# A change to a kernel

A Trainium2 kernel in raw Bass. Each change is traced through the code before it is run; then its result is given, and at the end why.

## The inputs

From the reference program:

~~~python
D_MODEL = 2048
BATCH = 1
SEQ = 256
DEPTH = 2
DEC_BATCH = 8
DEC_SEQ = 8
PAST_LEN = 2048
PAGE_SIZE = 128
N_META = 16
N_EVEN = (DEPTH + 1) // 2
N_ODD = DEPTH // 2
D_A = D_MODEL // 2
H_A = 8
BS_A = D_A // H_A
CONV_A = 4
C_RG = 8.0
D_B = D_MODEL // 2
H_B = 8
DK_B = D_B // H_B
DV_B = D_B // H_B
CHUNK_B = 64
LB_FLOOR = 1e-30
D_C = D_MODEL // 2
GROUP_C = 16
G_C = D_C // GROUP_C
P_C = 64
D_FF = ((8 * D_MODEL // 3 + 127) // 128) * 128
CONV_F = 3
EPS = 1e-6
EVEN_SPLITS = (D_A, D_A, D_B, D_B, D_B, D_B)
EVEN_SPLIT_IDX = tuple(int(v) for v in np.cumsum(EVEN_SPLITS)[:-1])
kernel_name = "hybrid_rglru_hgrn2_s5_convffn_step"
F32 = jnp.float32
~~~

The reference program's inputs, by name, type and shape:

~~~text
x_prompt: float32 [1, 256, 2048]
x_sample: float32 [8, 8, 2048]
state_a_conv: float32 [1, 8, 3, 1024]
state_a_h: float32 [1, 8, 1024]
state_b_S: float32 [1, 8, 8, 128, 128]
state_c_re: float32 [1, 8, 64, 64]
state_c_im: float32 [1, 8, 64, 64]
state_ffn_conv: float32 [2, 8, 2, 5504]
meta_tokens: float32 [16, 2048]
g_mix: float32 [2, 2048]
w_in_e: float32 [1, 2048, 6144]
conv_a_w: float32 [1, 4, 1024]
conv_a_b: float32 [1, 1024]
w_ra: float32 [1, 8, 128, 128]
b_ra: float32 [1, 8, 128]
w_ia: float32 [1, 8, 128, 128]
b_ia: float32 [1, 8, 128]
lam_a: float32 [1, 1024]
lb_logits: float32 [1, 1024]
gn_b: float32 [1, 1024]
w_out_e: float32 [1, 2048, 2048]
w_in_c: float32 [1, 2048, 1024]
lam_re: float32 [1, 64, 64]
lam_im: float32 [1, 64, 64]
log_dt: float32 [1, 64]
bmat_re: float32 [1, 64, 64, 16]
bmat_im: float32 [1, 64, 64, 16]
cmat_re: float32 [1, 64, 16, 64]
cmat_im: float32 [1, 64, 16, 64]
d_skip: float32 [1, 1024]
w_glu_v: float32 [1, 1024, 2048]
w_glu_g: float32 [1, 1024, 2048]
g_ffn: float32 [2, 2048]
w_up: float32 [2, 2048, 5504]
w_gate: float32 [2, 2048, 5504]
conv_f_w: float32 [2, 3, 5504]
conv_f_b: float32 [2, 5504]
w_down: float32 [2, 5504, 2048]
g_final: float32 [2048]
~~~

## The kernel

This version passes the check below. Parts that the changes do not touch are left out, as marked.

~~~python
import numpy as np
import concourse.bass as bass
from concourse import mybir
from contextlib import ExitStack
F32 = mybir.dt.float32
F32R = mybir.dt.float32r
U32 = mybir.dt.uint32
ALU = mybir.AluOpType
ACT = mybir.ActivationFunctionType
ds = bass.ds
P = 128
D = 2048
DC = D // P
META, SEQ = 16, 256
TP = META + SEQ
NS, LS = 8, 8
T = TP + NS * LS
DA = D // 2
HEADS = DA // P
FFC = 43
# ... lines 21 to 23 left out
RING = 4
TILE_K = 8
TW = TILE_K * P
# ... lines 27 to 29 left out
CH = 16
# ... lines 31 to 35 left out
LEVELS = (0, 1, 2, 4, 8, 16, 32, 64, 128, 256)
# ... lines 37 to 40 left out
DECAYS = {2: (0, 168), 4: (168, 84), 8: (252, 42), 16: (294, 17), 32: (311, 8), 64: (319, 4), 128: (323, 2)}
# ... lines 42 to 57 left out
class Steps:
    def __init__(self, eng, sem):
        self.eng, self.sem, self.base, self.k, self.i, self.per = eng, sem, 0, 0, None, 0
    def then(self, ins):
        ins.then_inc(self.sem, 1)
        self.k += 1
        if self.i is None:
            self.eng.wait_ge(self.sem, self.base + self.k)
        else:
            self.eng.wait_ge(self.sem, self.i * self.per + (self.base + self.k))
# ... lines 68 to 71 left out
    def need(self, k):
        if self.i is None:
            self.eng.wait_ge(self.sem, self.base + k)
        else:
            self.eng.wait_ge(self.sem, self.i * self.per + (self.base + k))
# ... lines 77 to 83 left out
class Phase:
# ... lines 85 to 93 left out
    def bank(self, r):
        return r % self.banks
def plan():
    out, t, g = {}, 0, 0
    rows = [("head", HEADS, 12, 6, 3), ("wout", 8, 4, 2, 2)]
# ... lines 99 to 121 left out
def build(nc, a, o):
    PH, _ = plan()
    ctx = ExitStack()
    with ctx:
        def sb(name, shape, dt=F32):
            return ctx.enter_context(nc.sbuf_tensor(name, shape, dt))
        def sem(name):
            return ctx.enter_context(nc.semaphore(name))
        X = sb("X", [P, DC, T])
        raw = sb("raw", [P, RING, TW])
        wh = sb("wh", [P, RING, TW], F32R)
        wl = sb("wl", [P, RING, TW], F32R)
        prm = sb("prm", [P, PCOLS])
        ident = sb("ident", [P, P])
        ones = sb("ones", [P, P])
        masks = sb("masks", [P, 4])
# ... lines 138 to 146 left out
        def place(name, shape, at, dt=F32):
# ... lines 148 to 153 left out
        def union(at, *items):
            out = []
            for name, shape in items:
                t, at = place(name, shape, at)
                out.append(t)
            return out
        xin, rows = union(at_u, ("xin", [P, 3, D]), ("rows", [P, 9, P]))
        (XA, CT, IG, AA, HH, GA, Q, FZ, V, GB, SB, K, FM, QF, W, OB, TK, TV, TVM, WR, SS, SR, FE, FT, AT, AX, EM, M8) = union(
            at_u, ("XA", [P, 363]), ("CT", [P, 363]), ("IG", [P, T]), ("AA", [P, T]), ("HH", [P, T]), ("GA", [P, T]),
            ("Q", [P, T]), ("FZ", [P, T]), ("V", [P, T]), ("GB", [P, T]), ("SB", [P, T]), ("K", [P, 3 * P]),
            ("FM", [P, T]), ("QF", [P, T]), ("W", [P, T]), ("OB", [P, T]), ("TK", [P, 3, P]), ("TV", [P, 3, P]),
            ("TVM", [P, NS, P]), ("WR", [P, 2, P]), ("SS", [P, NS, P]), ("SR", [P, P]), ("FE", [P, NS]),
            ("FT", [P, 368]), ("AT", [P, T]), ("AX", [P, P + 2 * CH]), ("EM", [P, 339]), ("M8", [P, NS]))
# ... lines 167 to 185 left out
        r5, CN, CX, Bn, BX, B2, io5, zz = union(
            0, ("r5", [PAIRS, 16, P]), ("CN", [P, 2, 8, P5]), ("CX", [P, 2, 8, P]), ("Bn", [P, 2, PAIRS, C5]),
            ("BX", [P, 2, 8, P]), ("B2", [P, 2, PAIRS, C5]), ("io5", [2 * PAIRS, NS, P]), ("zz", [P, 4, PAIRS]))
        GS, VT = union(at_u, ("GS", [P, T]), ("VT", [P, T]))
        yg, yo = union(at_u, ("yg", [P, 2, T]), ("yo", [P, 3, D]))
        wide = [ctx.enter_context(nc.psum_tensor(f"banks{2 * i}", [P, 2, 512], F32)) for i in range(2)]
        bank = [wide[i // 2][:, i % 2, :] for i in range(4)]
        bank += [ctx.enter_context(nc.psum_tensor(f"bank{i}", [P, 512], F32)) for i in range(4, 8)]
# ... lines 194 to 199 stand in the diff
        landed = [sem(f"landed{s}") for s in range(RING)]
        rounded = sem("rounded")
        split = sem("split")
        used = sem("used")
        evac = sem("evac")
        h_hi, h_lo = sem("h_hi"), sem("h_lo")
        act_hi, act_lo = sem("act_hi"), sem("act_lo")
        ssq_added = sem("ssq_added")
        ms_done = sem("ms_done")
# ... lines 209 to 215 stand in the diff
        lam_v, lam_a = sem("lam_v"), sem("lam_a")
        out_dma = sem("out_dma")
        sg, sk, gated = sem("sg"), sem("sk"), sem("gated")
        lv_ready, lv_done, lv_taken = sem("lv_ready"), sem("lv_done"), sem("lv_taken")
        ks_end, tvm, masks_made = sem("ks_end"), sem("tvm"), sem("masks_made")
# ... lines 221 to 226 left out
        wr_in, ss_in, s_out = sem("wr_in"), sem("ss_in"), sem("s_out")
# ... lines 228 to 230 left out
        in5, a5v, a5a, t5, c5, x5, x5a = (sem(n) for n in ("in5", "a5v", "a5a", "t5", "c5", "x5", "x5a"))
        scan5, scan5p, a16, fs_t, fs_c, y5v, y5g = (sem(n) for n in ("scan5", "scan5p", "a16", "fs_t", "fs_c", "y5v", "y5g"))
        local_y, carried, zv_made, zp_made, z_used = (sem(n) for n in ("local_y", "carried", "zv_made", "zp_made", "z_used"))
# ... lines 234 to 239 stand in the diff
            return t[:, ds(c, 1), r, :].rearrange("p a t -> p (a t)")
        def col(name, k=0):
            return prm[:, COL[name] + k:COL[name] + k + 1]
        def dcol(name, i, k=0):
            return prm[:, ds(i + (COL[name] + k), 1)]
        def padded(t, start, pitch):
            return t[:, start:start + NS * pitch].rearrange("p (s w) -> p s w", w=pitch)
        def samples(t):
            return t[:, TP:T].rearrange("p (s w) -> p s w", w=LS)
        def decays(h):
            if h == 1:
                return FM[:, 0:T]
            at, n = DECAYS[h]
# ... lines 253 to 255 left out
        def halves_of(t, h, half):
            return t.rearrange("p (b two w) -> p b two w", two=2, w=h)[:, :, half, :]
        EM_AT = {1: 0, 2: 168, 4: 252, 8: 294, 16: 311, 32: 319, 64: 323}
# ... lines 259 to 263 left out
        def scan_local(eng, st, q0, q1, coef, prod0, prod1, total):
            nq = q1 - q0
            at = lambda v, w: v[:, :, q0:q1, :, ds(w, 1)].rearrange("p r q c a -> p r q (c a)")
# ... lines 267 to 278 left out
            with st.eng.Fori(0, CH - 1) as i:
                st.enter(i, 3)
                step(at(xp5, i), at(xp5, i + 1), PCH)
                st.leave(CH - 1)
        def spread(eng, z, q, states):
            S = states.unsqueeze(3).to_broadcast([P, 2, CH, CH])
            for k, planes in enumerate((TT[:, 1::-1, q, :], TT[:, 2:0:-1, q, :])):
                ins = eng.tensor_tensor(z[:, 2 * k:2 * k + 2, :].rearrange("p k (c w) -> p k c w", w=CH),
                                        planes.unsqueeze(2).to_broadcast([P, 2, CH, CH]), S, ALU.mult)
            return ins
        def place_of(q):
# ... lines 290 to 319 stand in the diff
                            w[k0 * P:(k0 + kn) * P, ds(c, P)].rearrange("(k p) n -> p k n", p=P)) \
# ... lines 321 to 327 stand in the diff
                for j in range(4):
                    load(PH["wout"], i, j, a["w_out_e"][0], 8 * (j % 2), 8, i * (2 * P) + (j // 2) * P)
            def ffn(l):
                for p, (f0, n) in enumerate(PARTS):
                    with e.Fori(0, n) as i:
                        for j in range(4):
                            load(PH[f"up{l}{p}"], i, j, a["w_up" if j < 2 else "w_gate"][l], 8 * (j % 2), 8, i * P + f0 * P)
                    with e.Fori(0, 8) as i:
# ... lines 336 to 347 left out
        def _(e):
            sc = nc.scalar
            def round_tile(ph, i, j):
                e.wait_ge(landed[j % RING], (ph.slot_use(i, j) + 1) * 16)
                e.wait_ge(used, ph.tile(i, j) + 1 + RING)
                sc.activation(wh[:, j % RING, :], raw[:, j % RING, :], ACT.Copy).then_inc(rounded, 1)
            def hi_of_x(ph, i, r, g, c):
                e.wait_ge(evac, ph.group(i, r) + 1 + BANK_CREDIT)
                sc.activation(part(h, c, 0), one(X, c), ACT.Copy, scale=prm[:, ds(c + g, 1)]).then_inc(h_hi, 1)
# ... lines 357 to 379 stand in the diff
                for j in range(12):
# ... lines 381 to 386 stand in the diff
                        sc.activation(K[:, 0:T], FZ[:], ACT.Sigmoid, scale=-1.0).then_inc(sk, 1)
                    if j == 7:
                        e.wait_ge(conv_in, n)
                        sc.activation(CT[:, 0:360], XA[:, 3:363], ACT.Identity, scale=dcol("conv_a_w", i, 24),
                                      bias=dcol("conv_a_b", i)).then_inc(ct, 1)
                    if j == 8:
                        e.wait_ge(vt, n)
                        sc.activation(TV[:, 0:2, :], BO[:, 0:256].rearrange("p (a n) -> p a n", a=2), ACT.Copy)
                        sc.activation(TV[0:80, 2, :], BO[0:80, 256:384], ACT.Copy).then_inc(tv_copied, 1)
# ... lines 396 to 398 left out
                    if j == 10:
                        e.wait_ge(gates, n)
                        sc.activation(RT[:], BM[0][:, 0:T], ACT.Sigmoid, bias=dcol("b_ra", i))
                        sc.activation(IG[:], BM[1][:, 0:T], ACT.Sigmoid, bias=dcol("b_ia", i)).then_inc(gates_read, 1)
                        e.wait_ge(gates_read, n)
                        sc.activation(AA[:], RT[:], ACT.Exp, scale=tiny[:, 0, ds(i, 1)]).then_inc(aa, 1)
                        sc.activation(CT[:, 0:T], RT[:], ACT.Tanh, scale=tiny[:, 0, ds(i, 1)]).then_inc(th, 1)
                    if j == 11:
                        e.wait_ge(t_in, n)
                        sc.activation(RT[:], RT[:], ACT.Sqrt, scale=-1.0).then_inc(mu, 1)
            def end_of(i, j):
                n = i + 1
                if j == 0:
                    e.wait_ge(kt, n)
                    sc.activation(TK[:, 0:2, :], BM[0][:, 0:256].rearrange("p (a n) -> p a n", a=2), ACT.Copy)
                    sc.activation(TK[0:80, 2, :], BM[0][0:80, 256:384], ACT.Copy).then_inc(tk_copied, 1)
                    e.wait_ge(evac, ph.group(i, 5) + 1 + BANK_CREDIT)
                    sc.activation(GA[:], GA[:], ACT.Gelu_apprx_tanh).then_inc(ga, 1)
                if j == 1:
                    e.wait_ge(inter, n + 1)
                    sc.activation(OB[:], BO[:, 0:T], ACT.Copy)
                    sc.activation(W[:], BO[:, 0:T], ACT.Square).then_inc(oo, 1)
                    e.wait_ge(u_ready, n)
                    e.wait_ge(s_out, i * 32 + 16)
                    sc.activation(SR[:], BA[0][:, 0:P], ACT.Copy).then_inc(sr_copied, 1)
                if j == 2:
                    e.wait_ge(oa, n)
                    sc.activation(part(act, i * 2, 0), HH[:], ACT.Copy).then_inc(act_hi, 1)
                if j == 5:
                    e.wait_ge(s_done, n * NS + NS)
# ... lines 429 to 433 left out
                if j == 6:
                    e.wait_ge(ob, n)
                    sc.activation(part(act, i * 2 + 1, 0), OB[:], ACT.Copy).then_inc(act_hi, 1)
# ... lines 437 to 447 left out
            def store_rows(src, parts, dst_p, dst_s):
                for q, r0, n, whose, to in parts:
                    dst = dst_p if whose == "p" else dst_s
                    e.dma_start(dst[to:to + n], src[r0:r0 + n, q, :]).then_inc(out_dma, 16)
            for q in range(3):
                w = (P, 216 - P, 72)[q]
                e.wait_ge(nc_t, q + 1)
                sc.activation(orow[0:w, q, :], BM[q % 2][0:w, 0:P], ACT.Copy).then_inc(nc_c, 1)
# ... lines 456 to 460 left out
            def ffn(l, gnext):
                for q in range(6):
                    w = min(P, 688 - q * P)
                    e.wait_ge(sf_t, l * 6 + q + 1)
                    sc.activation(SF.rearrange("p a f -> p (a f)")[:, q * P:q * P + w], BM[q % 2][:, 0:w], ACT.Copy).then_inc(sf_c, 1)
                norm_root(NORMS[f"up{l}0"])
                for p, (f0, n) in enumerate(PARTS):
                    ph = PH[f"up{l}{p}"]
                    cc = l * FFC + f0
                    with e.Fori(0, n) as i:
                        for j in range(4):
                            round_tile(ph, i, j)
                            if j == 1:
                                e.wait_ge(up_in, i + (cc + 1))
                                sc.activation(CV[:, 0:UPW - 2], UP[:, 2:UPW], ACT.Identity,
                                              scale=dcol("conv_f_w", i, (l * 3 + 2) * FFC + f0),
                                              bias=dcol("conv_f_b", i, l * FFC + f0)).then_inc(cv0, 1)
# ... lines 478 to 480 left out
                            if j == 3:
                                e.wait_ge(prod, i + (cc + 1))
                                sc.activation(part(act, i, 0), AC[:], ACT.Copy).then_inc(act_hi, 1)
# ... lines 484 to 491 left out
                for q in range(7):
                    w = min(P, 774 - q * P)
                    e.wait_ge(nc_t, 3 + l * 7 + q + 1)
                    sc.activation(orow[0:w, q, :], BM[q % 2][0:w, 0:P], ACT.Copy).then_inc(nc_c, 1)
# ... lines 496 to 510 left out
            sc.activation(r5[:, 11, :], r5[:, 9, :], ACT.Sin, scale=0.5).then_inc(a5a, 1)
# ... lines 512 to 514 left out
            for k in range(PAIRS):
                for r in range(2):
                    e.wait_ge(x5, 2 * k + r + 1)
                    sc.activation(xs[:, r, k, :], (BA if k % 2 == 0 else BM)[r][:, 0:T], ACT.Copy).then_inc(x5a, 1)
            for k, c in enumerate(YORDER):
# ... lines 520 to 522 left out
                sc.activation(act[:, c, 0, :], ys5[:, k % 2], ACT.Copy).then_inc(act_hi, 1)
            for s in range(9):
                e.wait_ge(fs_t, s + 1)
                sc.activation(io5o[:, s, :], BM[s % 2][0:2 * PAIRS, 0:P], ACT.Copy).then_inc(fs_c, 1)
# ... lines 527 to 531 left out
            with e.Fori(0, ph.bodies) as i:
                for j in range(4):
                    round_tile(ph, i, j)
                    if j % 2:
                        e.wait_ge(used, ph.tile(i, j) + 1 + CREDIT)
                        sc.activation(GS[:], bank[j][:, 0:T], ACT.Sigmoid).then_inc(gsig, 1)
# ... lines 538 to 541 left out
            for c in range(DC):
                e.wait_ge(y_t, c + 1)
                sc.activation(yo[:, 0:2, c * P:(c + 1) * P], bank[c % 2][:, 0:256].rearrange("p (a n) -> p a n", a=2), ACT.Copy)
                sc.activation(yo[0:64, 2, c * P:(c + 1) * P], bank[c % 2][0:64, 256:384], ACT.Copy).then_inc(y_c, 1)
# ... lines 546 to 552 left out
            e.wait_ge(s_out, 32 * HEADS + 16)
        @block.gpsimd
        def _(e):
            gp = nc.gpsimd
            st = Steps(e, pchain)
            def square(xc, first):
                if first:
                    gp.tensor_tensor(ssq[:], xc, xc, ALU.mult).then_inc(ssq_added, 1)
                else:
                    st.then(gp.tensor_tensor(sq[:], xc, xc, ALU.mult))
                    gp.tensor_tensor(ssq[:], ssq[:], sq[:], ALU.add).then_inc(ssq_added, 1)
            for c in range(DC):
                e.wait_ge(x_c, c + 1)
                if c:
                    e.wait_ge(ssq_added, c)
                square(X[:, c, :], c == 0)
            e.wait_ge(once, 1)
            with e.Fori(0, HEADS) as i:
                n = i + 1
                e.dma_start(WR[:, 0, :], a["w_ra"][0, ds(i, 1)].rearrange("a k n -> k (a n)")).then_inc(wr_in, 16)
                e.dma_start(WR[:, 1, :], a["w_ia"][0, ds(i, 1)].rearrange("a k n -> k (a n)")).then_inc(wr_in, 16)
                st.enter(i, POOL_HEAD)
                e.wait_ge(gated, n)
# ... lines 576 to 578 left out
                e.wait_ge(evac, PH["head"].group(i, 1) + 1 + BANK_CREDIT)
                e.wait_ge(inter, i + 1)
                gp.tensor_tensor(QF[:], Q[:], FM[:], ALU.mult).then_inc(lv_ready, 1)
                for s in range(1, NLV - 1):
                    h, cols = LEVELS[s], level_cols(LEVELS[s])
# ... lines 584 to 589 left out
                    else:
                        gp.tensor_tensor(K[:, 0:P], K[:, 0:P], decays(h)[:, 1:2].to_broadcast([P, P]), ALU.mult).then_inc(lv_ready, 1)
                    if s == 5:
                        e.wait_ge(s_done, i * NS + NS)
# ... lines 594 to 599 left out
                gp.tensor_tensor(K[:, 0:TP - CH], K[:, 0:TP - CH], decays(CH)[:, PCH - 1:PCH].to_broadcast([P, TP - CH]), ALU.mult)                     .then_inc(ks_end, 1)
                st.need(ends)
                e.wait_ge(tv_copied, n)
                gp.tensor_tensor(TVM[0:80], TV[0:80, 2:3, :].to_broadcast([80, NS, P]),
                                 M8[0:80].unsqueeze(2).to_broadcast([80, NS, P]), ALU.mult).then_inc(tvm, 1)
# ... lines 605 to 609 left out
            def squares(ph, groups, norm):
                e.wait_ge(ms_done, norm)
                st.then(gp.memset(ssq[:], 0.0))
                with e.Fori(0, ph.bodies) as i:
                    st.enter(i, 2)
                    for r in range(2):
                        e.wait_ge(evac, ph.group(i, groups[r]) + 1 + BANK_CREDIT)
                        e.wait_ge(ssq_added, i * 2 + (norm * DC + r))
                        square(one(X, i * 2 + r), False)
                    st.leave(ph.bodies)
            def load_past(l):
                src = a["state_ffn_conv"][l].rearrange("s r (c p) -> (s r c) p", p=P)
                for q in range(6):
                    w = min(P, 688 - q * P)
                    e.dma_start(srow[0:w, q, :], src[q * P:q * P + w]).then_inc(sf_in, 16)
            e.wait_ge(act_lo, 2 * HEADS)
            e.wait_ge(s_out, 32 * HEADS + 16)
# ... lines 627 to 629 left out
            e.wait_ge(evac, PH["win"].group(0, 0) + BANK_CREDIT)
# ... lines 631 to 655 left out
            gp.tensor_copy(A16[:, 1, 1, :], im[:, :, CH - 1]).then_inc(a16, 1)
# ... lines 657 to 672 left out
        def _(e):
            v = nc.vector
            st = Steps(e, dchain)
            def split_tile(ph, i, j):
                e.wait_ge(rounded, ph.tile(i, j) + 1 + RING)
                v.tensor_tensor(wl[:, j % RING, :], raw[:, j % RING, :], wh[:, j % RING, :].bitcast(F32), ALU.subtract) \
                    .then_inc(split, 1)
            def multiplied(ph, i, j):
                e.wait_ge(used, ph.tile(i, j) + 1 + CREDIT)
            def lo_of_x(c, g, hn):
                e.wait_ge(h_hi, hn)
                hi = part(h, c, 0).bitcast(F32)
                v.scalar_tensor_tensor(out=part(h, c, 1), in0=one(X, c), scalar=prm[:, ds(c + g, 1)], in1=hi,
                                       op0=ALU.mult, op1=ALU.subtract).then_inc(h_lo, 1)
            def norm_inverse(n):
                e.wait_ge(ms_done, n + 1)
                st.then(v.tensor_scalar(rs[:], BO[:, 0:T], 1.0 / D, EPS, ALU.mult, ALU.add))
                v.reciprocal(rs[:], rs[:]).then_inc(ms_inv, 1)
                e.wait_ge(rstd, n + 1)
            v.memset(tiny[:, 11, 0:1], 0.0).then_inc(split, CREDIT)
            v.memset(tiny[:, 11, 1:2], 0.0).then_inc(used, CREDIT)
            v.memset(tiny[:, 11, 2:3], 0.0).then_inc(evac, BANK_CREDIT)
            v.memset(tiny[:, 11, 3:4], 0.0).then_inc(inter, 1)
# ... lines 696 to 713 stand in the diff
            st.then(v.scalar_tensor_tensor(out=tiny[:, 3, :], in0=lam, scalar=-1.0, in1=lam, op0=ALU.mult, op1=ALU.max))
            v.tensor_tensor(tiny[:, 5, :], lb, lb, ALU.subtract).then_inc(lam_v, 1)
            e.wait_ge(lam_a, 1)
            st.then(v.tensor_scalar(tiny[:, 7, :], tiny[:, 4, :], 2.0, None, ALU.add))
# ... lines 718 to 724 left out
            st.then(v.scalar_tensor_tensor(out=tiny[:, 9, :], in0=tiny[:, 9, :], scalar=1.0, in1=tiny[:, 7, :],
                                           op0=ALU.add, op1=ALU.mult))
            st.then(v.tensor_scalar(tiny[:, 10, :], lam, -1.0, 0.0, ALU.mult, ALU.max))
            st.then(v.scalar_tensor_tensor(out=tiny[:, 9, :], in0=tiny[:, 9, :], scalar=2.0, in1=tiny[:, 10, :],
                                           op0=ALU.mult, op1=ALU.add))
            st.then(v.tensor_scalar(rate, tiny[:, 9, :], -C_RG, None, ALU.mult))
            st.then(v.reciprocal(tiny[:, 5, :], tiny[:, 6, :]))
            st.then(v.tensor_tensor(tiny[:, 5, :], tiny[:, 5, :], tiny[:, 6, :], ALU.mult))
            st.then(v.tensor_tensor(tiny[:, 5, :], tiny[:, 5, :], tiny[:, 5, :], ALU.subtract))
# ... lines 734 to 753 stand in the diff
                v.tensor_tensor(dst, bank[ph.bank(r)][:, 0:T], rs[:], ALU.mult).then_inc(evac, 1)
                e.wait_ge(evac, ph.group(i, r) + 1 + BANK_CREDIT)
            def head(i, ended):
                n = i + 1
                def level(s):
                    h, src = LEVELS[s], BA[s % 2]
# ... lines 760 to 764 left out
                    if h == 0:
                        v.copy_predicated(AT[:, 0:2 * P].rearrange("p (a n) -> p a n", a=2),
                                          ident[:].bitcast(U32).unsqueeze(1).to_broadcast([P, 2, P]),
                                          src[:, 0:2 * P].rearrange("p (a n) -> p a n", a=2)).then_inc(lv_taken, 1)
                        ins = v.copy_predicated(AT[0:80, 2 * P:T], ident[0:80, 0:80].bitcast(U32), src[0:80, 2 * P:T])
                    elif h < P:
                        cols = level_cols(h)
# ... lines 772 to 780 left out
                for j in range(12):
                    if ended and j == 0:
                        end_of(i - 1, -1)
                    if j == 2:
                        e.wait_ge(sk, n)
                        st.then(v.tensor_scalar(FM[:], FM[:], tiny[:, 2, ds(i, 1)], tiny[:, 1, ds(i, 1)], ALU.mult, ALU.add))
                        v.tensor_scalar(K[:, 0:T], K[:, 0:T], tiny[:, 2, ds(i, 1)], None, ALU.mult).then_inc(gated, 1)
                    if j in LV_HALF:
                        level(LV_HALF[j])
                    split_tile(ph, i, j)
                    if j in LV_END:
                        level(LV_END[j])
# ... lines 793 to 798 stand in the diff
                    if j == 5:
                        take(i, V[:], 2)
                    if j == 7:
                        multiplied(ph, i, 7)
                        pv = bank[ph.bank(3)][:, 0:T]
                        v.tensor_tensor(XA[:, 3:3 + TP], pv[:, 0:TP], rs[:, 0:TP], ALU.mult)
                        v.tensor_tensor(XAs[:, :, 3:3 + LS], samples(pv), samples(rs), ALU.mult).then_inc(evac, 1)
                        past = prm[:, COL["a_conv"]:COL["a_conv"] + 192].rearrange("p (s r c) -> p s r c", r=3, c=HEADS)
# ... lines 807 to 812 left out
                            st.then(v.scalar_tensor_tensor(out=CT[:, 0:360], in0=XA[:, k:k + 360], scalar=dcol("conv_a_w", i, 8 * k),
                                                           in1=CT[:, 0:360], op0=ALU.mult, op1=ALU.add))
                        v.scalar_tensor_tensor(out=XC[:, 0:TP], in0=XA[:, 0:TP], scalar=dcol("conv_a_w", i), in1=CT[:, 0:TP],
                                               op0=ALU.mult, op1=ALU.add)
                        v.scalar_tensor_tensor(out=samples(XC), in0=XAs[:, :, 0:LS], scalar=dcol("conv_a_w", i),
                                               in1=CTs[:, :, 0:LS], op0=ALU.mult, op1=ALU.add).then_inc(xc, 1)
# ... lines 819 to 822 left out
                        st.then(v.scalar_tensor_tensor(out=GB[:], in0=GB[:], scalar=dcol("gn_b", i), in1=SB[:],
                                                       op0=ALU.mult, op1=ALU.mult))
# ... lines 825 to 836 left out
            def end_of(i, j):
# ... lines 838 to 853 left out
                if j == 3:
                    e.wait_ge(act_hi, i * 2 + 1)
                    v.tensor_tensor(part(act, i * 2, 1), HH[:], part(act, i * 2, 0).bitcast(F32), ALU.subtract).then_inc(act_lo, 1)
# ... lines 857 to 860 left out
                if j == 6:
# ... lines 862 to 865 left out
                    v.tensor_tensor(part(act, i * 2 + 1, 1), OB[:], part(act, i * 2 + 1, 0).bitcast(F32), ALU.subtract).then_inc(act_lo, 1)
# ... lines 867 to 873 left out
            def add_to_x(ph, i, r, j, g, norm):
                c = i * 2 + r
                multiplied(ph, i, j)
                v.tensor_tensor(one(X, c), one(X, c), bank[ph.bank(r)][:, 0:T], ALU.add).then_inc(evac, 1)
# ... lines 878 to 885 left out
            def ffn(l, gnext, norm_next):
                if l == 0:
                    e.wait_ge(nc_t, 3)
                e.wait_ge(s_out, 32 * HEADS + 16)
# ... lines 890 to 892 left out
                for p, (f0, n) in enumerate(PARTS):
# ... lines 894 to 897 left out
                    with e.Fori(0, n) as i:
                        st.enter(i, 1)
                        for j in range(4):
                            split_tile(ph, i, j)
                            if j == 1:
# ... lines 903 to 905 left out
                                v.tensor_tensor(UPs[:, :, 2:2 + LS], samples(pv), samples(rs), ALU.mult).then_inc(evac, 1)
# ... lines 907 to 914 left out
                                v.scalar_tensor_tensor(out=CV[:, 0:UPW - 2], in0=UP[:, 0:UPW - 2], scalar=w(i, 0),
                                                       in1=CV[:, 0:UPW - 2], op0=ALU.mult, op1=ALU.add).then_inc(cv2, 1)
                            if j == 3:
                                multiplied(ph, i, 3)
                                v.tensor_tensor(GT[:], bank[1][:, 0:T], rs[:], ALU.mult).then_inc(evac, 1)
# ... lines 920 to 994 left out
            with e.Fori(2, ph.bodies) as i:
                for j in range(4):
                    split_tile(ph, i, j)
                    if j % 2:
                        multiplied(ph, i, j)
                        v.tensor_tensor(one(U5, i * 2 + j // 2), bank[ph.bank(j // 2)][:, 0:T], rs[:], ALU.mult).then_inc(evac, 1)
# ... lines 1001 to 1020 left out
            for b in range(8):
                dst = (CTm if b < 4 else BTm)[:, b % 2 * 4:b % 2 * 4 + 4, b % 4 // 2, :]
                e.wait_ge(t5, b + 2)
                v.tensor_copy(dst, BM[(b + 1) % 2][:].rearrange("p (j n) -> p j n", j=4)).then_inc(c5, 1)
            e.wait_ge(t5, 10)
            v.tensor_copy(st5.rearrange("p s r k -> p (s r k)"), BM[1][:]).then_inc(c5, 1)
# ... lines 1027 to 1048 left out
            def y_of(k):
# ... lines 1050 to 1052 left out
                v.scalar_tensor_tensor(out=ys5[:, k % 2], in0=U5[:, YORDER[k], :], scalar=col("d_skip", YORDER[k]),
                                       in1=bank[YBANK[k]][:, 0:T], op0=ALU.mult, op1=ALU.add).then_inc(y5v, 1)
            def y_lo(k):
                c = YORDER[k]
                e.wait_ge(act_hi, 16 + FFC + k + 1)
                v.tensor_tensor(act[:, c, 1, :], ys5[:, k % 2], act[:, c, 0, :].bitcast(F32), ALU.subtract).then_inc(act_lo, 1)
# ... lines 1059 to 1072 left out
            with e.Fori(0, ph.bodies) as i:
                st.enter(i, 2)
                for j in range(4):
                    split_tile(ph, i, j)
                    if j % 2:
# ... lines 1078 to 1080 left out
                        v.tensor_tensor(one(X, c), one(X, c), VT[:], ALU.add).then_inc(evac, 2)
# ... lines 1082 to 1088 left out
                v.scalar_tensor_tensor(out=yg[:, c % 2, :], in0=X[:, c, :], scalar=col("g_final", c), in1=rs[:],
                                       op0=ALU.mult, op1=ALU.mult).then_inc(yg_done, 1)
        @block.tensor
        def _(e):
            pe = nc.tensor
            def tile(ph, i, j, kn, x, b, first, last, halfway=None, t0=0):
                e.wait_ge(split, ph.tile(i, j) + 1 + CREDIT)
# ... lines 1096 to 1104 left out
                ins.then_inc(used, 1)
# ... lines 1106 to 1108 left out
                return lambda k: (h[:, k0 + k, 0, :], h[:, k0 + k, 1, :])
            def from_act(k0):
                return lambda k: (act[:, k0 + k, 0, :], act[:, k0 + k, 1, :])
# ... lines 1112 to 1135 stand in the diff
                if s == 0:
                    e.wait_ge(evac, ph_head.group(i, 1) + 1 + BANK_CREDIT)
                    e.wait_ge(gated, i + 1)
# ... lines 1139 to 1142 left out
                key = lambda k: K[:, k * P:(k + 1) * P]
# ... lines 1144 to 1146 left out
                elif h < P:
                    for k in range(3 if h <= 8 else 2):
                        w = min(P, level_cols(h) - k * P)
                        ins = pe.matmul(out[:, k * P // 2:(k * P + w) // 2].rearrange("p (b w) -> p b w", w=h), key(k),
                                        halves_of(QF[:, k * P:k * P + w], h, 1), start=True, stop=True)
                elif h == P:
                    ins = pe.matmul(out[:, 0:P], key(0), QF[:, P:2 * P], start=True, stop=True)
                else:
                    for k in range(2):
                        ins = pe.matmul(out[:, k * CH:(k + 1) * CH], key(k), QF[:, 2 * P:TP], start=True, stop=True)
                ins.then_inc(lv_done, 1)
            def head(i, ended):
                n = i + 1
# ... lines 1160 to 1171 stand in the diff
                        end_of(i - 1, j)
                    if j == 7:
                        e.wait_ge(evac, ph.group(i, 2) + 1 + BANK_CREDIT)
                        for k in range(3):
                            w = min(P, T - k * P)
                            ins = pe.transpose(BO[0:w, k * P:(k + 1) * P], V[:, k * P:k * P + w], ident[:])
                        ins.then_inc(vt, 1)
                    if j == 9:
# ... lines 1180 to 1182 left out
                        pe.matmul(BM[1][:, 0:T], WR[:, 1, :], XC[:], start=True, stop=True).then_inc(gates, 1)
# ... lines 1184 to 1190 left out
            def end_of(i, j):
# ... lines 1192 to 1206 left out
                if j == 1:
# ... lines 1208 to 1211 left out
                    for b in range(2):
                        ins = pe.matmul(BM[b][:], TK[0:80, 2, :], TVM[0:80, 4 * b:4 * b + 4, :].rearrange("p m v -> p (m v)"),
                                        start=True, stop=True)
                    ins.then_inc(u_ready, 1)
                if j == 3:
                    e.wait_ge(sr_copied, n)
                if j == 5:
# ... lines 1219 to 1225 stand in the diff
            keys_turned(HEADS - 1)
            for j in range(6):
                end_of(HEADS - 1, j)
            mixed = lambda k0: (lambda k: (act[:, (2 * (k0 + k)) if k0 + k < 8 else (2 * (k0 + k - 8) + 1), 0, :],
                                           act[:, (2 * (k0 + k)) if k0 + k < 8 else (2 * (k0 + k - 8) + 1), 1, :]))
            e.wait_ge(act_lo, 2 * HEADS)
            ph = PH["wout"]
            with e.Fori(0, ph.bodies) as i:
# ... lines 1234 to 1238 left out
            for q, src in enumerate((flatn[:, 0:P], flatn[:, P:216], hlast.rearrange("p s c -> p (s c)"))):
                if q == 2:
                    e.wait_ge(nc_c, 1)
                pe.transpose(BM[q % 2][0:src.shape[1], 0:P], src, ident[:]).then_inc(nc_t, 1)
            def ffn(l):
                e.wait_ge(sf_in, 16 * 6 * (l + 1))
                for q in range(6):
# ... lines 1246 to 1248 left out
                    pe.transpose(BM[q % 2][:, 0:w], srow[0:w, q, :], ident[0:w, 0:w]).then_inc(sf_t, 1)
                mean_squares(NORMS[f"up{l}0"])
                e.wait_ge(h_lo, DC * (2 if l == 0 else 4))
# ... lines 1252 to 1266 left out
                flat = NCF.rearrange("p s r f -> p (s r f)")
                e.wait_ge(nc_v, l + 1)
                for q in range(7):
# ... lines 1270 to 1272 left out
                    pe.transpose(BM[q % 2][0:w, 0:P], flat[:, q * P:q * P + w], ident[:]).then_inc(nc_t, 1)
            ffn(0)
            mean_squares(NORMS["win"])
            e.wait_ge(h_lo, 3 * DC)
# ... lines 1277 to 1287 left out
            for b in range(8):
# ... lines 1289 to 1292 left out
                src = (CX if b < 4 else BX)[:, b % 4 // 2]
# ... lines 1294 to 1301 left out
            e.wait_ge(evac, PH["glu"].group(0, 0) + BANK_CREDIT)
# ... lines 1303 to 1343 left out
            for s in range(9):
                if s >= 2:
                    e.wait_ge(fs_c, s - 1)
                pe.transpose(BM[s % 2][0:2 * PAIRS, 0:P], fin5[:, s].rearrange("p r q -> p (r q)"), ident[:]).then_inc(fs_t, 1)
# ... lines 1348 to 1370 left out
def kernel(**inputs):
# ... lines 1372 to 1374 left out
    rows = np.arange(P)
# ... lines 1376 to 1385 left out
~~~

## The check

Each version is built for the chip and then run in the instruction-level simulator with its race detector on. The run must end, and the outputs must be finite and agree with the reference within bounds. A version can fail by a data race, a semaphore race, a deadlock, NaN or inf, wrong values, a read of memory that it has not written, or a refusal by the build. The simulator fills memory that was never written with NaN and refuses most reads of bytes that still belong to an earlier tile.

## Change 1, to the kernel above

~~~diff
--- before.py
+++ after.py
@@ -194,6 +194,7 @@
         BA = (bank[3], bank[4])
         BM = (bank[5], bank[6])
         BO = bank[7]
+        XB = (*bank[0:5], BO)
         m0v, sumv = wide
         A5v = BO[:, 0:4 * DVE_PAIRS].rearrange("p (k r q) -> p k r q", k=2, r=2)
         SP = wide[0][:, :, 0:DVE_PAIRS * CH].rearrange("p r (q c) -> p r q c", c=CH)
@@ -209,7 +210,8 @@
         ms_inv = sem("ms_inv")
         rstd = sem("rstd")
         dchain, pchain = sem("dchain"), sem("pchain")
-        consts_in, rows_in, x_in = sem("consts_in"), sem("rows_in"), sem("x_in")
+        consts_in, gains_in, rows_in = sem("consts_in"), sem("gains_in"), sem("rows_in")
+        x_in = [sem(f"x_in{g}") for g in range(4)]
         rows_t, rows_c = sem("rows_t"), sem("rows_c")
         x_t, x_c = sem("x_t"), sem("x_c")
         once = sem("once")
@@ -234,6 +236,24 @@
         gsig = sem("gsig")
         yg_done, y_t, y_c = sem("yg_done"), sem("y_t"), sem("y_c")
         block = ctx.enter_context(nc.Block())
+        flat = lambda x: x.rearrange("(c p) -> c p", p=P)
+        rowsets = [
+            [(a["g_mix"].rearrange("l (c p) -> (l c) p", p=P), 32), (a["g_ffn"].rearrange("l (c p) -> (l c) p", p=P), 32),
+             (flat(a["g_final"]), 16)],
+            *[[(a["conv_f_w"].rearrange("l k (c p) -> (l k c) p", p=P)[86 * q:86 * q + 86], 86)] for q in range(3)],
+            [(a["conv_f_b"].rearrange("l (c p) -> (l c) p", p=P), 86)],
+            [(a["conv_a_w"][0].rearrange("k (c p) -> (k c) p", p=P), 32), (flat(a["conv_a_b"][0]), 8),
+             (a["b_ra"][0], 8), (a["b_ia"][0], 8), (flat(a["lam_a"][0]), 8), (flat(a["lb_logits"][0]), 8),
+             (flat(a["gn_b"][0]), 8), (flat(a["d_skip"][0]), 8)],
+            [(a["state_a_h"][0].rearrange("s (c p) -> (s c) p", p=P), 64)],
+            *[[(a["state_a_conv"][0].rearrange("s r (c p) -> (s r c) p", p=P)[96 * q:96 * q + 96], 96)] for q in range(2)],
+        ]
+        def x_columns(eng, g):
+            xp, xsm = a["x_prompt"][0], a["x_sample"].rearrange("s t d -> (s t) d")
+            cols = slice(g * (D // 4), (g + 1) * (D // 4))
+            for t, r0, r1, src in ((0, 0, META, a["meta_tokens"]), (0, META, P, xp[0:P - META]), (1, 0, P, xp[P - META:2 * P - META]),
+                                   (2, 0, META, xp[2 * P - META:SEQ]), (2, META, META + NS * LS, xsm)):
+                eng.dma_start(xin[r0:r1, t, cols], src[:, cols]).then_inc(x_in[g], 16)
         def one(t, c):
             return t[:, ds(c, 1), :].rearrange("p a t -> p (a t)")
         def part(t, c, r):
@@ -290,30 +310,9 @@
             return 4 * YORDER.index(q // 4) + q % 4 + 1
         @block.sync
         def _(e):
-            flat = lambda x: x.rearrange("(c p) -> c p", p=P)
-            rowsets = [
-                [(a["g_mix"].rearrange("l (c p) -> (l c) p", p=P), 32), (a["g_ffn"].rearrange("l (c p) -> (l c) p", p=P), 32),
-                 (flat(a["g_final"]), 16)],
-                *[[(a["conv_f_w"].rearrange("l k (c p) -> (l k c) p", p=P)[86 * q:86 * q + 86], 86)] for q in range(3)],
-                [(a["conv_f_b"].rearrange("l (c p) -> (l c) p", p=P), 86)],
-                [(a["conv_a_w"][0].rearrange("k (c p) -> (k c) p", p=P), 32), (flat(a["conv_a_b"][0]), 8),
-                 (a["b_ra"][0], 8), (a["b_ia"][0], 8), (flat(a["lam_a"][0]), 8), (flat(a["lb_logits"][0]), 8),
-                 (flat(a["gn_b"][0]), 8), (flat(a["d_skip"][0]), 8)],
-                [(a["state_a_h"][0].rearrange("s (c p) -> (s c) p", p=P), 64)],
-                *[[(a["state_a_conv"][0].rearrange("s r (c p) -> (s r c) p", p=P)[96 * q:96 * q + 96], 96)] for q in range(2)],
-            ]
             e.dma_start(ident[:], a["c_ident"]).then_inc(consts_in, 16)
-            e.dma_start(masks[:], a["c_masks"]).then_inc(consts_in, 16)
-            xp, xsm = a["x_prompt"][0], a["x_sample"].rearrange("s t d -> (s t) d")
-            for dst, src in ((xin[0:META, 0, :], a["meta_tokens"]), (xin[META:P, 0, :], xp[0:P - META]),
-                             (xin[:, 1, :], xp[P - META:2 * P - META]), (xin[0:META, 2, :], xp[2 * P - META:SEQ]),
-                             (xin[META:META + NS * LS, 2, :], xsm)):
-                e.dma_start(dst, src).then_inc(x_in, 16)
-            for q, sets in enumerate(rowsets):
-                r = 0
-                for src, n in sets:
-                    e.dma_start(rows[r:r + n, q, :], src).then_inc(rows_in, 16)
-                    r += n
+            for g in (0, 2, 3):
+                x_columns(e, g)
             def load(ph, i, j, w, k0, kn, c):
                 e.wait_ge(split, ph.tile(i, j) + 1)
                 e.dma_start(raw[:, j % RING, 0:kn * P].rearrange("p (k n) -> p k n", k=kn),
@@ -321,7 +320,16 @@
                     .then_inc(landed[j % RING], 16)
             ph = ph_head = PH["head"]
             columns = [3 * DA, 2 * DA, 4 * DA, 0, 5 * DA, DA]
-            with e.Fori(0, HEADS) as i:
+            for j in range(12):
+                load(ph, 0, j, a["w_in_e"][0], 8 * (j % 2), 8, columns[j // 2])
+                if j == RING - 1:
+                    e.dma_start(masks[:], a["c_masks"]).then_inc(rows_in, 16)
+                    for q, sets in enumerate(rowsets):
+                        r = 0
+                        for src, n in sets if q else ():
+                            e.dma_start(rows[r:r + n, q, :], src).then_inc(rows_in, 16)
+                            r += n
+            with e.Fori(1, HEADS) as i:
                 for j in range(12):
                     load(ph, i, j, a["w_in_e"][0], 8 * (j % 2), 8, (i + 1) * P + (columns[j // 2] - P))
             with e.Fori(0, 8) as i:
@@ -357,23 +365,37 @@
             def norm_root(n):
                 e.wait_ge(ms_inv, n + 1)
                 sc.activation(rs[:], rs[:], ACT.Sqrt).then_inc(rstd, 1)
-            for q in range(9):
+            r = 0
+            for src, n in rowsets[0]:
+                e.dma_start(rows[r:r + n, 0, :], src).then_inc(gains_in, 16)
+                r += n
+            x_columns(e, 1)
+            def row_columns(q):
                 w = (80, 86, 86, 86, 86, 88, 64, 96, 96)[q]
                 c0 = (0, 80, 166, 252, 338, 424, 512, 576, 672)[q]
                 e.wait_ge(rows_t, q + 1)
                 sc.activation(prm[:, c0:c0 + w], BM[q % 2][:, 0:w], ACT.Copy).then_inc(rows_c, 1)
+            def round_first(j):
+                e.wait_ge(landed[j], 16)
+                sc.activation(wh[:, j, :], raw[:, j, :], ACT.Copy).then_inc(rounded, 1)
+            row_columns(0)
+            e.wait_ge(rows_c, 1)
+            for c in range(DC):
+                e.wait_ge(x_t, c + 1)
+                sc.activation(X[:, c, :], XB[c % 6][:, 0:T], ACT.Copy).then_inc(x_c, 1)
+                sc.activation(h[:, c, 0, :], XB[c % 6][:, 0:T], ACT.Copy, scale=col("g_mix", c)).then_inc(h_hi, 1)
+                if c in (9, 12):
+                    round_first((c - 9) // 3)
+            for q in range(1, 9):
+                row_columns(q)
             e.wait_ge(rows_c, 9)
-            for c in range(DC):
-                e.wait_ge(x_c, c + 1)
-                sc.activation(h[:, c, 0, :], X[:, c, :], ACT.Copy, scale=col("g_mix", c)).then_inc(h_hi, 1)
+            e.wait_ge(used, RING)
+            for j in (2, 3):
+                round_first(j)
             e.wait_ge(lam_v, 1)
             sc.activation(tiny[:, 4, :], tiny[:, 3, :], ACT.Exp, scale=-1.0)
             sc.activation(tiny[:, 6, :], tiny[:, 5, :], ACT.Exp).then_inc(lam_a, 1)
-            for j in range(RING):
-                e.wait_ge(landed[j], 16)
-                e.wait_ge(used, j + 1)
-                sc.activation(wh[:, j, :], raw[:, j, :], ACT.Copy).then_inc(rounded, 1)
-            norm_root(0)
+            ph = ph_head = PH["head"]
             ph = ph_head = PH["head"]
             def head(i, ended):
                 n = i + 1
@@ -381,6 +403,8 @@
                     round_tile(ph, i, j)
                     if ended:
                         end_of(i - 1, j)
+                    if j == 1 and not ended:
+                        norm_root(0)
                     if j == 1:
                         e.wait_ge(evac, ph.group(i, 0) + 1 + BANK_CREDIT)
                         sc.activation(FM[:], FZ[:], ACT.Sigmoid).then_inc(sg, 1)
@@ -696,18 +720,32 @@
             v.memset(tiny[:, 11, 4:5], 0.0).then_inc(s_done, NS)
             v.memset(tiny[:, 11, 5:6], 0.0).then_inc(s_out, 16)
             v.memset(ones[:], 1.0)
-            for c in range(DC):
-                e.wait_ge(x_t, c + 1)
-                v.tensor_copy(X[:, c, :], bank[c % 2][:, 0:T]).then_inc(x_c, 1)
-            e.wait_ge(rows_t, 9)
-            e.wait_ge(x_t, DC)
-            v.memset(XA[:, 0:3], 0.0)
             v.memset(AT[:], 0.0)
-            v.memset(K[:, T:3 * P], 0.0).then_inc(once, 1)
+            e.wait_ge(consts_in, 16)
+            for w in EM_AT:
+                n = P // (2 * w)
+                at = EM_AT[w]
+                st.then(v.tensor_reduce(EM[:, at:at + n], halves_of(ident[:], w, 0), mybir.AxisListType.X, ALU.add))
+                v.tensor_copy(EM[:, at + n:at + 2 * n], EM[:, at:at + n])
+                if w <= 8:
+                    n3 = 40 // w if w < 8 else 1
+                    v.tensor_copy(EM[:, at + 2 * n:at + 2 * n + n3], EM[:, at:at + n3])
+            v.tensor_reduce(M8[:], ident[:, CH:CH + NS * LS].rearrange("p (m w) -> p m w", w=LS), mybir.AxisListType.X, ALU.add) \
+                .then_inc(masks_made, 1)
+            def split_first(j):
+                e.wait_ge(rounded, j + 1)
+                v.tensor_tensor(wl[:, j, :], raw[:, j, :], wh[:, j, :].bitcast(F32), ALU.subtract).then_inc(split, 1)
             for c in range(DC):
                 e.wait_ge(h_hi, c + 1)
                 v.scalar_tensor_tensor(out=h[:, c, 1, :], in0=X[:, c, :], scalar=col("g_mix", c), in1=h[:, c, 0, :].bitcast(F32),
                                        op0=ALU.mult, op1=ALU.subtract).then_inc(h_lo, 1)
+                if c in (11, 14):
+                    split_first((c - 11) // 3)
+            e.wait_ge(x_t, DC)
+            v.memset(XA[:, 0:3], 0.0)
+            v.memset(K[:, T:3 * P], 0.0).then_inc(once, 1)
+            for j in (2, 3):
+                split_first(j)
             lam = prm[:, COL["lam_a"]:COL["lam_a"] + HEADS]
             lb = prm[:, COL["lb"]:COL["lb"] + HEADS]
             e.wait_ge(rows_c, 9)
@@ -734,20 +772,6 @@
             st.then(v.tensor_scalar(tiny[:, 5, :], tiny[:, 5, :], 0.0, 1.0, ALU.max, ALU.min))
             st.then(v.tensor_scalar(lbm, tiny[:, 5, :], 1e-30, None, ALU.max))
             st.then(v.tensor_scalar(oml, tiny[:, 5, :], -1.0, 1.0, ALU.mult, ALU.add))
-            for j in range(RING):
-                e.wait_ge(rounded, j + 1)
-                v.tensor_tensor(wl[:, j, :], raw[:, j, :], wh[:, j, :].bitcast(F32), ALU.subtract).then_inc(split, 1)
-            for w in EM_AT:
-                n = P // (2 * w)
-                at = EM_AT[w]
-                st.then(v.tensor_reduce(EM[:, at:at + n], halves_of(ident[:], w, 0), mybir.AxisListType.X, ALU.add))
-                v.tensor_copy(EM[:, at + n:at + 2 * n], EM[:, at:at + n])
-                if w <= 8:
-                    n3 = 40 // w if w < 8 else 1
-                    v.tensor_copy(EM[:, at + 2 * n:at + 2 * n + n3], EM[:, at:at + n3])
-            v.tensor_reduce(M8[:], ident[:, CH:CH + NS * LS].rearrange("p (m w) -> p m w", w=LS), mybir.AxisListType.X, ALU.add) \
-                .then_inc(masks_made, 1)
-            norm_inverse(0)
             ph = ph_head = PH["head"]
             def take(i, dst, r):
                 multiplied(ph, i, 2 * r + 1)
@@ -793,6 +817,8 @@
                     if ended:
                         end_of(i - 1, j)
                     if j == 1:
+                        if not ended:
+                            norm_inverse(0)
                         take(i, FZ[:], 0)
                     if j == 3:
                         take(i, Q[:], 1)
@@ -1112,24 +1138,26 @@
             def mean_squares(n):
                 e.wait_ge(ssq_added, (n + 1) * DC)
                 pe.matmul(BO[:, 0:T], ones[:], ssq[:], start=True, stop=True).then_inc(ms_done, 1)
-            e.wait_ge(consts_in, 32)
-            e.wait_ge(rows_in, 16 * 18)
-            for q in range(9):
+            def rows_turned(q):
                 w = (80, 86, 86, 86, 86, 88, 64, 96, 96)[q]
+                pe.transpose(BM[q % 2][:, 0:w], rows[0:w, q, :], ident[0:w, 0:w]).then_inc(rows_t, 1)
+            e.wait_ge(consts_in, 16)
+            e.wait_ge(gains_in, 48)
+            rows_turned(0)
+            for c in range(DC):
+                if c % 4 == 0:
+                    e.wait_ge(x_in[c // 4], 80)
+                if c >= 6:
+                    e.wait_ge(h_hi, c - 5)
+                for t in range(3):
+                    n = (P, P, T - 2 * P)[t]
+                    ins = pe.transpose(XB[c % 6][:, t * P:t * P + n], xin[0:n, t, c * P:(c + 1) * P], ident[0:n, 0:n])
+                ins.then_inc(x_t, 1)
+            e.wait_ge(rows_in, 16 * 16)
+            for q in range(1, 9):
                 if q >= 2:
                     e.wait_ge(rows_c, q - 1)
-                pe.transpose(BM[q % 2][:, 0:w], rows[0:w, q, :], ident[0:w, 0:w]).then_inc(rows_t, 1)
-            e.wait_ge(x_in, 80)
-            for c in range(DC):
-                if c >= 2:
-                    e.wait_ge(x_c, c - 1)
-                for t in range(3):
-                    n = (P, P, T - 2 * P)[t]
-                    ins = pe.transpose(bank[c % 2][:, t * P:t * P + n], xin[0:n, t, c * P:(c + 1) * P], ident[0:n, 0:n])
-                ins.then_inc(x_t, 1)
-            e.wait_ge(once, 1)
-            mean_squares(0)
-            e.wait_ge(h_lo, DC)
+                rows_turned(q)
             ph = ph_head = PH["head"]
             def level(i, s):
                 h, out = LEVELS[s], BA[s % 2]
@@ -1160,12 +1188,17 @@
                 for j in range(12):
                     if j % 2 == 0:
                         free(ph, i, j // 2)
+                    if not ended and j < 2:
+                        e.wait_ge(h_lo, 8 * (j + 1))
                     half = None
                     if j in LV_HALF:
                         half = lambda: level(i, LV_HALF[j])
                     elif j == 0 and ended:
                         half = lambda: keys_turned(i - 1)
                     tile(ph, i, j, 8, from_h(8 * (j % 2)), ph.bank(j // 2), j % 2 == 0, j % 2 == 1, half)
+                    if not ended and j == 1:
+                        e.wait_ge(masks_made, 1)
+                        mean_squares(0)
                     if j in LV_END:
                         level(i, LV_END[j])
                     if ended:
@@ -1219,7 +1252,6 @@
                     e.wait_ge(oo, n)
                     e.wait_ge(s_done, n * NS + NS)
                     pe.matmul(BM[1][:, 0:T], ones[:], W[:], start=True, stop=True).then_inc(oms, 1)
-            e.wait_ge(masks_made, 1)
             head(0, False)
             with e.Fori(1, HEADS) as i:
                 head(i, True)
~~~

### Trace

1. Hunks in order.
- `XB = (*bank[0:5], BO)`: a six-bank tuple, banks 0 to 4 and 7.
- Semaphores: `gains_in` is new, and `x_in` becomes four semaphores.
- `rowsets` and `x_columns` move to build scope. `x_columns` loads `xin` by 512-column quarter, five DMAs each.
- Sync queue: ident, quarters 0, 2 and 3, head body 0's twelve tiles unrolled, with masks and the row sets other than 0 after tile 3. The loop then starts at 1.
- ACT: gain rows and quarter 1 by DMA. It now evacuates `X` and `h` hi from PSUM, with `round_first` interleaved, and `norm_root(0)` moves into `head` at j = 1.
- DVE: the `X` copies go. `AT`, `EM` and `M8` are filled early, `once` comes later and loses `rows_t`, and `norm_inverse(0)` moves to j = 1.
- PE: row 0, the x columns, then rows 1 to 8. `mean_squares(0)` comes after tile 1, and `masks_made` moves there.

2. Do the DMA counts match? Set 0 has three DMAs on `gains_in`, and the wait is 48. The rest are 3 + 1 + 8 + 1 + 2 = 15, plus masks, which is 16 against `e.wait_ge(rows_in, 16 * 16)`. Each `x_in[g]` gets 5 × 16 = 80, and the wait is 80. Every wait takes the full total.

3. Can the x pipeline overwrite a bank?
- At c = 6, PE waits `h_hi` ≥ 1. This comes from ACT's second read of `XB[0]` for c = 0, after the X copy on the same FIFO queue.
- At c = 11 (`BO` again) the wait is 6, which is c = 5's read. At c = 15 (bank 3) it is 10, which is c = 9's.
- Rows use banks 5 and 6, which `XB` omits. Row q = 2 waits `rows_c` ≥ 1, and q = 8 waits 7.
No overwrite is found.

4. Does `h` read `prm` before it is written? `row_columns(0)` is followed by `e.wait_ge(rows_c, 1)` before the loop, and columns 0 to 79 hold the gains. DVE's low half waits `h_hi` ≥ c + 1, which follows ACT's write of `X[:, c, :]` on the same queue. Both operands have been written by then.

5. Does head tile 0 write bank 0 while ACT still reads c = 12 there? PE waits only for `h_lo` ≥ 8 at j = 0. Earlier on PE, however, row 8 waited `rows_c` ≥ 7. Every `rows_c` beyond 1 comes from ACT instructions after all 16 x columns. That closes banks 0 to 4 and `BO`, so `mean_squares(0)` may write `BO`.

6. Is there a deadlock around the moved norm?
- PE's tile 0 needs `split` ≥ 5 if the seed `CREDIT` is 4, as the paired waits imply. `split_first(0)` gives it, after `round_first(0)`.
- Tile 1 comes next, then `mean_squares(0)`, which needs 16 from Pool. Pool's `square` loop needs `x_c` only.
- ACT's `round_tile(0, 0)` and `(0, 1)` need tiles 0 and 1, after which `norm_root(0)` waits `ms_inv`.
- DVE at j = 1 splits first, then inverts, then waits `rstd`.
- Sync's loads 4 and 5 wait on `split` 5 and 6, and the row DMAs stand in front of them with no wait.
There is no cycle in the printed lines.

7. Early writes into the union: do `AT`, `EM` and `M8` lie over `xin` or `rows`? Both unions start at `at_u`. In 4-byte words, `xin` takes 0 to 6144 and `rows` takes 9 × 128 = 1152 more, up to 7296. In the second union:
- XA and CT end at 726, and IG to SB (nine of 336) end at 3750.
- K ends at 4134, FM, QF, W and OB at 5478, TK at 5862 and TV at 6246.
- TVM ends at 7270, WR at 7526, SS at 8550, SR at 8678, FE at 8686 and FT at 9054. AT follows, then AX, EM and M8.
`AT`, `EM` and `M8` start at 9054 or later, clear of 7296. The memsets of `XA` and `K` lie under `xin`, and both follow `e.wait_ge(x_t, DC)`.

8. That sum leaves one name straddling the end: WR starts at 7270, while `rows` ends at 7296. Row set q = 8 occupies 7168 to 7296, so on that unrounded sum `WR[:, 0, 0:26]` shares bytes with `rows[:, 8, 102:128]`. The body of `place` is left out. Rounding tiles to 32 or 64 bytes would add 40 bytes (XA and CT only), putting WR at byte 29120 against 29184, which still overlaps. In bytes unrounded it is 29080 against 29184. Only coarser rounding would separate them.

9. Who orders these bytes?
- The writer is Pool's `e.dma_start(WR[:, 0, :], a["w_ra"]...)`, directly after `e.wait_ge(once, 1)` at i = 0. All Pool lines before it are printed; they wait `x_c`, `ssq_added` and `once`.
- Before the change, `once` followed `e.wait_ge(rows_t, 9)`, so the transpose of row set 8 had ended. The change deletes that line. `once` now follows `h_hi` ≥ 16, `x_t` ≥ 16 and `split_first(0)` and `(1)`.
- The readers and writers on the other side are sync's DMAs into `rows[0:96, 8, :]` and PE's `rows_turned(8)`. PE reaches it after `rows_in` ≥ 256 and `rows_c` ≥ 7.

10. Does something indirect order them? `h_hi` 16 comes from ACT before `row_columns(1)`. `x_t` 16 comes from PE before `e.wait_ge(rows_in, 16 * 16)`. `split_first(0)` and `(1)` depend on `landed[0]` and `landed[1]`, which were issued before the row DMAs. None implies that row set 8 has landed or been transposed. The first `w_ra` DMA can therefore write while the row DMA is in flight or PE reads. The Trainium skill's DMA page says that DMAs are ordered only by their completion semaphores, and none links these two.

11. Remaining places. DVE's `masks` reads now depend on `rows_in` through PE, ACT and DVE's `rows_c` ≥ 9. Later writes of TV and TVM follow PE's own later work, so rows are done by then.

12. Weighing: waits, counts, banks and values close. The lost `rows_t` wait leaves `WR` unordered against `rows` set 8 on every schedule, and a race detector sees it however the timing falls. Corrupted last columns of the conv state would follow only on some timings. The one reservation is the unseen rounding in `place`. The forecast is a data race on the shared SBUF bytes.

Verdict before the run: it fails with a data race (chance of passing: 10 in 100).

### Result

The version failed with a data race.

~~~text
RaceCondition: Single-core race (core 0)
WRITE(WR_72) without proper synchronization with prior op READ(rows_52) which is PE instruction #57, but this WRITE is only synchronized with PE instructions through #49. The current op is SDMA packets on SWDGE queue 0 (qPoolDynamic) engines 0,1,2,3,4,5,6,7,8,9,10,11,12,13,14,15 (#0 on engine 0).
Prior Instruction I-5225 :  PE Matmult wait:S[rows_c]>=7 out=[dt.float32@bank5_set:[[512, 128], [1, 96]]] in=[dt.float32@ident_set:[[128, 96], [1, 96]], dt.float32@rows_52_set+1024:[[1152, 96], [1, 128]]] start_tensor_calc=True stop_tensor_calc=True is_transpose=True tile_size=(128, 128) tile_position=(0, 0)  update:S[rows_t]++1
Current Instruction I-2497 :  PL DMACopy out=[dt.float32@WR_72_set:[[256, 128], [1, 128]], R64[Pool_bcreg0_lo:Pool_bcreg0_hi]] in=[dt.float32@in_w_ra_set:R[Pool_tmp_2495][[128, 128], [1, 128]], R64[Pool_bcreg0_lo:Pool_bcreg0_hi]] queue=qPoolDynamic mode=Copy oob_is_err=True cce_op=AluOpType.bypass single_packet=False ant_dge_precooked=False  update:S[wr_in]+=16
~~~

## Trying a fix

Steps 8 to 10 found this fault: Pool's `w_ra` write into `WR` overtakes PE's matmult reading `rows` at column 1024, row set 8. A repair must make that DMA wait for `rows_t` 9; Pool, its only issuer, is the narrowest place.

~~~diff
--- before.py
+++ after.py
@@ -592,4 +592,5 @@
                 square(X[:, c, :], c == 0)
             e.wait_ge(once, 1)
+            e.wait_ge(rows_t, 9)
             with e.Fori(0, HEADS) as i:
                 n = i + 1
~~~

The ninth `rows_t` increment is attached to the transpose of row set 8, which itself follows the full `rows_in` count, so both the read and the landing DMAs precede `WR`. No deadlock should arise: Pool has finished its squares, and PE's rows need only ACT and sync, neither of which needs the head DMAs before then. The remaining risk is a second fault that the early stop hid, likely in the moved norm or left-out step counts. Chance of passing: 82 in 100.

The patched version passed the check.

The run confirms that the `rows_t` wait removes the reported race and that no other fault stops the check; the patched version was not run on a chip. The patch cures the fault. It gives up starting head 0's `WR` loads before row set 8 is turned. The wait could also stand on DVE in front of `once`; the splits of tiles 2 and 3, which follow it there, already come after `rows_c` 9, because `split_first` waits for ACT's `round_first`. The try says that a repair must make the DMA wait for `rows_t` 9; that is too strict, since placing `WR` at bytes clear of `rows`, if the layout has room, would also remove the race.

## Why change 1 failed

Two accesses to shared bytes from different queues, at least one of them a write, need a chain of semaphores between them; the message and the code bear this out. Before the change, that chain ran through DVE's `rows_t` wait in front of `once`. The Trainium skill's DMA page adds that nothing orders DMAs across the 16 engines, so the row DMA and the `w_ra` DMA also need a completion semaphore in the chain between them. A chip could therefore take corrupted conv state or corrupted `w_ra`; not run.

The trace in hindsight. The forecast was right, and for the real cause. Steps 8 to 10 decided it.

Three side statements are false or incomplete. Step 5: "PE waits only for `h_lo` ≥ 8 at j = 0"; the code also calls `free(ph, i, j // 2)`, and `tile` waits on `split`. Step 6: "Pool's `square` loop needs `x_c` only"; it also waits `e.wait_ge(ssq_added, c)` and, through `st.then`, `pchain`. Step 9: its list of the waits on Pool before the DMA, "`x_c`, `ssq_added` and `once`", leaves out `pchain` in the same way. None of the three affects the finding.

Step 8 rested on the left-out body of `place`; the message settles that the bytes do overlap. Step 6 assumed that `CREDIT` is 4. The patched version shows that no other fault stopped the check.

To carry over. When a change deletes a wait in front of a shared semaphore such as `once`, list every access that semaphore releases on other queues and add up the union's offsets. Where a released write overlaps another buffer, that buffer's earlier reads and writes on other queues must be ordered before it by some wait or explicit drain, remaining or new.
